# Two transformer blocks with sliding-window, retention, pooling and forget-gate attention mixers

A Trainium2 kernel in raw Bass, and a series of changes to it. Each change is traced through the code, then its result is given.

The kernel streams 218 weight pieces from DRAM through three `raw` buffers. ACT and DVE split each piece into a high and a low float32r part in one of five slots, and every product with such a piece is three PE matmuls over high and low parts. Results collect in eight PSUM banks handed out in rotation by `Banks`, and are evacuated by ACT or DVE into SBUF buffers that are overlaid by phase from `XO`, `HO` and `FO`. One Python program is replayed once for each of the five engines. Each `do` raises its engine's semaphore by one and returns a token, later work waits on such tokens before it reads or overwrites, and generators such as `gates` and `swa_all` are woven together by `interleave`.

## The inputs

The reference program's inputs, by name, type and shape:

~~~text
x: float32 [1, 1024, 1024]
pre_mix_norm: float32 [1, 1024]
w_in: float32 [1, 1024, 5888]
w_ret_out: float32 [1, 1024, 1024]
w_swa_out: float32 [1, 512, 1024]
w_out: float32 [1, 1024, 1024]
sinks: float32 [1, 8]
post_mix_norm: float32 [1, 1024]
pre_mlp_norm: float32 [1, 1024]
w_up: float32 [1, 1024, 4096]
w_down: float32 [1, 4096, 1024]
post_mlp_norm: float32 [1, 1024]
w_in_2: float32 [1, 1024, 2056]
b_f_2: float32 [1, 8]
pool_w_2: float32 [1, 4, 128, 128]
pool_scale_2: float32 [1, 512]
w_out_2: float32 [1, 1024, 1024]
ln1_g_2: float32 [1, 1024]
ln1_b_2: float32 [1, 1024]
w_mlp1_2: float32 [1, 1024, 4096]
w_mlp2_2: float32 [1, 4096, 1024]
ln2_g_2: float32 [1, 1024]
ln2_b_2: float32 [1, 1024]
~~~

## The kernel

This version passes the check below. Parts that the changes do not touch are left out, as marked.

~~~python
from contextlib import ExitStack
import numpy as np
import concourse.bass as bass
from concourse import mybir
F32 = mybir.dt.float32
F32R = mybir.dt.float32r
BF16 = mybir.dt.bfloat16
ACT = mybir.ActivationFunctionType
ALU = mybir.AluOpType
T = 1024
D = 1024
NT = 8
ALPHA = float(2.0 ** 0.25)
EPS = 1e-6
LN_EPS = 1e-5
NEG = -1e30
NPIECES = 218
SLOTS = 5
RAWS = 3
CW = 128 + 128 + 512 + 512 + 4 + 64
def constants():
    c = np.zeros((128, CW), np.float64)
# ... lines 23 to 37 left out
    return c.astype(np.float32), b.reshape(128, 2048).astype(np.float32)
class Engine:
    def __init__(self, sem, e):
        self.sem, self.e, self.count, self.seen = sem, e, 0, {}
    def wait(self, *tokens):
        for t in tokens:
            if t is None:
                continue
            sem, value = t
            if self.seen.get(id(sem), 0) >= value:
                continue
            self.seen[id(sem)] = value
            if self.e is not None:
                self.e.wait_ge(sem, value)
    def do(self, f, *tokens):
        self.wait(*tokens)
        self.count += 1
        if self.e is not None:
            f(self.e).then_inc(self.sem, 1)
        return (self.sem, self.count)
    def run(self, f):
        if self.e is not None:
            f(self.e)
    def now(self):
        return (self.sem, self.count) if self.count else None
class Banks:
    def __init__(self, tensors):
        self.t, self.at, self.freed = tensors, 0, [None] * len(tensors)
    def take(self):
        b = self.at
        self.at = (self.at + 1) % len(self.t)
        return b, self.t[b], self.freed[b]
    def give(self, b, token):
        self.freed[b] = token
class Pipeline:
    def __init__(self, n, *stages):
        self.n, self.stages, self.step = n, stages, 0
    def push(self, *_):
        for lag in reversed(range(len(self.stages))):
            t = self.step - lag
            if 0 <= t < self.n:
                self.stages[lag](t)
        self.step += 1
        if self.step == self.n:
            for _ in range(len(self.stages) - 1):
                self.push()
def interleave(main, side, ratio):
    live = [main, side]
    credit = 0.0
    while live:
        if main in live:
            credit += 1.0
            try:
                next(main)
            except StopIteration:
                live.remove(main)
        else:
            credit += 1e9
        while side in live and credit >= ratio:
            credit -= ratio
            try:
                next(side)
            except StopIteration:
                live.remove(side)
            if main not in live:
                credit = 1e9
def build(nc, wp, x_in, rows, small, cst, swab, poolw, wf, out, sg, cd):
    args = (wp, x_in, rows, small, cst, swab, poolw, wf, out, sg, cd)
    with ExitStack() as ctx:
        bank_t = [ctx.enter_context(nc.psum_tensor(f"bank{i}", [128, 512], F32)) for i in range(8)]
        block = ctx.enter_context(nc.Block())
        made, sems, said = {}, {}, []
        for reg, name in ((block.sync, "sp"), (block.scalar, "act"), (block.vector, "dve"), (block.gpsimd, "pool"),
                          (block.tensor, "pe")):
            @reg
            def _(e, name=name):
                said.append(program(nc, ctx, bank_t, made, sems, name, e, *args))
    assert all(d == said[0] for d in said)
    return said[0]
def program(nc, ctx, bank_t, made, sems, turn, engine, wp, x_in, rows, small, cst, swab, poolw, wf, out, sg, cd):
    base = (nc.sbuf_base + 31) // 32 * 32
    def at(name, kb, shape, dt=F32):
        if name not in made:
            made[name] = nc.alloc_sbuf_tensor_at(name, shape, dt, offset=base + int(kb * 1024))
        return made[name]
    def sem(name):
        if name not in sems:
            sems[name] = ctx.enter_context(nc.semaphore(name))
        return sems[name]
    banks = Banks(bank_t)
    pe, act, dve, pool, sp = (Engine(sem(f"s_{n}"), engine if n == turn else None) for n in ("pe", "act", "dve", "pool", "sp"))
    descs = []
    mark = {}
    XO, WO, RO, HO, CO, FO = 0, 32, 72, 84, 148, 149.625
    X = at("X", XO, [128, NT, D])
    whi = [at(f"whi{i}", WO + 4 * i, [128, 1024], F32R) for i in range(SLOTS)]
    wlo = [at(f"wlo{i}", WO + 20 + 4 * i, [128, 1024], F32R) for i in range(SLOTS)]
    raw = [at(f"raw{i}", RO + 4 * i, [128, 1024]) for i in range(RAWS)]
    ident = at("ident", CO, [128, 128])
    identb = at("identb", CO + 0.5, [128, 128], BF16)
    maskb = at("maskb", CO + 0.75, [128, 128], BF16)
    st = at("st", CO + 1, [128, 160])
    def H(name):
        return at(name + "hi", HO, [128, NT, T], F32R), at(name + "lo", HO + 32, [128, NT, T], F32R)
    def dma(dst, src, s, value, *tokens):
        sp.wait(*tokens)
        sp.run(lambda e: e.dma_start(dst, src).then_inc(s, 16))
        return (s, value)
    loads = {}
    def load(name, dst, src, *tokens):
        s = loads.setdefault(name, [sem("l_" + name), 0])
        s[1] += 16
        return dma(dst, src, s[0], s[1], *tokens)
    raw_sem = [sem(f"raw_{i}") for i in range(RAWS)]
    fetched, split_tok, slot_free = {}, {}, {}
    W = {"cur": 0, "split": 0}
    def fetch(n):
        if n >= NPIECES:
            return
        tokens = split_tok[n - RAWS] if n >= RAWS else ()
        fetched[n] = dma(raw[n % RAWS][:, :], wp[n], raw_sem[n % RAWS], 16 * (n // RAWS + 1), *tokens)
    def split(n):
        r, s = raw[n % RAWS], n % SLOTS
        a = act.do(lambda e: e.activation(whi[s][:, :], r[:, :], ACT.Copy), fetched[n], slot_free.get(n - SLOTS))
        b = dve.do(lambda e: e.tensor_tensor(out=wlo[s][:, :], in0=r[:, :], in1=whi[s][:, :].bitcast(F32),
                                             op=ALU.subtract), a)
        split_tok[n] = (a, b)
        fetch(n + RAWS)
    def ahead(limit):
        while W["split"] < min(limit, NPIECES):
            split(W["split"])
            W["split"] += 1
    def piece(*desc):
        n = W["cur"]
        W["cur"] += 1
        descs.append(desc)
        ahead(n + 1)
        pe.wait(*split_tok[n])
        return n
    def done(n, token):
        slot_free[n] = token
        ahead(n + SLOTS + 1)
    def hl(n):
        return whi[n % SLOTS], wlo[n % SLOTS]
    def mm3(out, sh, sl, mh, ml, first, last):
        pe.run(lambda e: e.matmul(out, sh, mh, start=first, stop=False))
        pe.run(lambda e: e.matmul(out, sh, ml, start=False, stop=False))
        f = lambda e: e.matmul(out, sl, mh, start=False, stop=last)
        if last:
            return pe.do(f)
        pe.run(f)
    def half_product(n, half, hi, lo, evac, *ready):
        wh, wl = hl(n)
        b, P, free = banks.take()
        pe.wait(free, *ready)
        for k in range(8):
            tok = mm3(P[:, :], wh[:, 128 * k:128 * k + 128], wl[:, 128 * k:128 * k + 128],
                      hi[:, k, 512 * half:512 * half + 512], lo[:, k, 512 * half:512 * half + 512], k == 0, k == 7)
            if k == 3:
                yield
        banks.give(b, evac(half, P, tok))
        if half == 1:
            done(n, tok)
        yield
    def feature_major(name, col, hi, lo, evac):
        n = piece("F", name, col)
        for half in range(2):
            yield from half_product(n, half, hi, lo, evac)
    def feature_major_start(name, cols, hi, lo, evacs, ready):
        ns = []
        for half in range(2):
            for c, evac in zip(cols, evacs):
                if half == 0:
                    ns.append(piece("F", name, c))
                run(half_product(ns[cols.index(c)], half, hi, lo, evac, *ready[4 * half + 3]))
    def token_major(name, col, hi, lo, evac):
        ns = [piece("T", name, col, 0), piece("T", name, col, 4)]
        for t in range(NT):
            b, P, free = banks.take()
            pe.wait(free)
            for k in range(8):
                wh, wl = hl(ns[k // 4])
                c = 256 * (k % 4)
                tok = mm3(P[:, 0:256], hi[:, k, 128 * t:128 * t + 128], lo[:, k, 128 * t:128 * t + 128],
                          wh[:, c:c + 256], wl[:, c:c + 256], k == 0, k == 7)
            banks.give(b, evac(t, P, tok))
            if t % 4 == 3:
                if t == 7:
                    for n in ns:
                        done(n, tok)
                yield
    def rows_group(name, ks, stat, acc, first, after=None, seed=None):
        mark["pre"] = pe.now()
        ns = [piece("D", name, k) for k in ks]
        for t in range(NT):
            for c in range(2):
                b, P, free = banks.take()
                pe.wait(free)
                for j, k in enumerate(ks):
                    wh, wl = hl(ns[j])
                    sh, sl = stat(k)
                    tok = mm3(P[:, :], sh[:, 128 * t:128 * t + 128], sl[:, 128 * t:128 * t + 128],
                              wh[:, 512 * c:512 * c + 512], wl[:, 512 * c:512 * c + 512], j == 0, j == len(ks) - 1)
                dst = acc[:, t, 512 * c:512 * c + 512]
                if seed is not None:
                    add, ok = seed(t)
                    a = dve.do(lambda e: e.tensor_tensor(out=dst, in0=P[:, :], in1=add[:, 512 * c:512 * c + 512], op=ALU.add),
                               tok, ok, *first)
                elif first:
                    a = act.do(lambda e, dst=dst, P=P: e.activation(dst, P[:, :], ACT.Copy), tok)
                else:
                    a = dve.do(lambda e, dst=dst, P=P: e.tensor_tensor(out=dst, in0=P[:, :], in1=dst, op=ALU.add),
                               tok, act.now() if c == 0 and t == 0 else None, dve.now())
                banks.give(b, a)
            if t == 7:
                for n in ns:
                    done(n, tok)
            if after is not None:
                after(t, a)
            if t % 2:
                yield
    def run(gen):
        for _ in gen:
            pass
    def transpose_split(src, t, hi, lo, tokens, free=()):
        for q in range(2):
            b, P, f = banks.take()
            pe.wait(f, *tokens)
            for j in range(4):
                k = 4 * q + j
                g = lambda e, j=j, k=k, P=P: e.transpose(P[:, 128 * j:128 * j + 128], src[:, 128 * k:128 * k + 128], ident[:, :])
                if j == 3:
                    tok = pe.do(g)
                else:
                    pe.run(g)
            pv = P[:, :].rearrange("p (j c) -> p j c", j=4)
            oh = hi[:, 4 * q:4 * q + 4, 128 * t:128 * t + 128]
            ol = lo[:, 4 * q:4 * q + 4, 128 * t:128 * t + 128]
            a = act.do(lambda e, oh=oh, pv=pv: e.activation(oh, pv, ACT.Copy), tok, *free)
            d = dve.do(lambda e, oh=oh, ol=ol, pv=pv: e.tensor_tensor(out=ol, in0=pv, in1=oh.bitcast(F32), op=ALU.subtract), a)
            banks.give(b, d)
        return tok, (a, d)
    def rstd(src, dst, scale, eps, *tokens):
        a = dve.do(lambda e: e.tensor_scalar(dst, src, scale, eps, ALU.mult, ALU.add), *tokens)
        a = act.do(lambda e: e.activation(dst, dst, ACT.Sqrt), a)
        return dve.do(lambda e: e.reciprocal(dst, dst), a)
    fetch(0)
    xt = [load(f"x{t}", X[:, t, :], x_in[128 * t:128 * t + 128, :]) for t in range(2)]
    id_ok = load("id", ident[:, :], cst[:, 0:128])
    gb = at("gb0", FO, [128, 1024])
    gb_ok = load("row", gb[:, :], rows[0].partition_broadcast(128))
    fetch(1)
    fetch(2)
    xt += [load(f"x{t}", X[:, t, :], x_in[128 * t:128 * t + 128, :]) for t in range(2, NT)]
    junk = at("junk0", FO + 4, [128, 1024])
    ht = [at(f"ht0{i}", FO + 8 + 4 * i, [128, 1024]) for i in range(2)]
    hhi, hlo = H("h")
    read = [None, None]
    rows_ok = {}
    sq_ok = {}
    def s_square(t):
        sq_ok[t] = act.do(lambda e: e.activation(junk[:, :], X[:, t, :], ACT.Square, accum_out=st[:, t:t + 1]), xt[t], sq_ok.get(t - 1))
    def s_scale(t):
        r = rstd(st[:, t:t + 1], st[:, 8 + t:9 + t], 1.0 / D, EPS, sq_ok[t])
        sq_ok[t] = dve.do(lambda e: e.scalar_tensor_tensor(ht[t % 2][:, :], X[:, t, :], st[:, 8 + t:9 + t], gb[:, :],
                                                           ALU.mult, ALU.mult), r, gb_ok, read[t % 2])
    def s_transpose(t):
        read[t % 2], rows_ok[t] = transpose_split(ht[t % 2], t, hhi, hlo, (sq_ok[t], id_ok))
    start = Pipeline(NT, s_square, s_scale, s_transpose)
    for t in range(NT):
        start.push()
    x_free = sq_ok[7]
    qs = at("qs", FO, [128, 4, T])
    ks = at("ks", FO + 16, [128, T])
    vs = at("vs", FO + 20, [128, NT, 128])
    sbias = at("sbias", FO + 24, [128, 8, 256])
    pt_ = [at(f"p{i}", FO + 32 + 8 * i, [128, 8, 256]) for i in range(2)]
    PT = [at(f"PT{i}", FO + 48 + 2 * i, [128, 512]) for i in range(4)]
    swa = at("swa", FO + 56, [128, 4, T])
    sig = [at(f"sig{i}", XO + 4 * i, [128, T]) for i in range(4)]
    vsT = at("vsT", XO + 16, [128, T])
    sb_ok = load("swab", sbias[:, :, :].rearrange("p h j -> p (h j)"), swab, read[0], read[1], pe.now(), dve.now())
    sink_ok = load("sink", st[:, 16:24], small["sinks"].partition_broadcast(128))
    def scaled_to(dst, scale, *tokens):
        def evac(half, P, tok):
            return act.do(lambda e: e.activation(dst[:, 512 * half:512 * half + 512], P[:, :], ACT.Copy, scale=scale), tok, *tokens)
        return evac
    feature_major_start("q_s", [0, 1, 2, 3], hhi, hlo,
                        [scaled_to(qs[:, m, :], 0.125, pe.now(), dve.now()) for m in range(4)], rows_ok)
    run(feature_major("k_s", 0, hhi, hlo, scaled_to(ks, 1.0)))
    run(feature_major("v_s", 0, hhi, hlo, scaled_to(vsT, 1.0, x_free)))
    vs_in = act.now()
    for q in range(2):
        b, P, f = banks.take()
        pe.wait(f, vs_in)
        for j in range(4):
            t = 4 * q + j
            tok = pe.do(lambda e, j=j, t=t, P=P: e.transpose(P[:, 128 * j:128 * j + 128], vsT[:, 128 * t:128 * t + 128], ident[:, :]))
        vs_ok = dve.do(lambda e, q=q, P=P: e.tensor_copy(vs[:, 4 * q:4 * q + 4, :].rearrange("p a c -> p (a c)"), P[:, :]), tok)
        banks.give(b, vs_ok)
    sig_free = [None] * 4
    gate_ok = {}
    gcount = [0]
    def gate_evac(index):
        i = index % 4
        toks = []
        def evac(half, P, tok):
            v = sig[i][:, 512 * half:512 * half + 512]
            a = act.do(lambda e: e.activation(v, P[:, :], ACT.Tanh, scale=0.5), tok, sig_free[i], x_free)
            p = pool.do(lambda e: e.tensor_scalar(v, v, 0.5, 0.5, ALU.mult, ALU.add), a)
            toks.append(p)
            if half == 1:
                sig_free[i] = gate_ok[index] = load(f"sg{i}", sg[index], sig[i][:, :], *toks)
            return a
        return evac
    def gates(which):
        for index in which:
            yield from feature_major("gate_s" if index < 8 else "gate_r", index % 8, hhi, hlo, gate_evac(index))
    p_free = [None, None]
    PT_free = [None] * 4
    ptn = [0]
    def swa_scores(n):
        p = pt_[n % 2]
        j0 = 128 if n == 0 else 0
        last = None
        for mm in range(2):
            pair = [banks.take(), banks.take()]
            for m in range(2 * mm, 2 * mm + 2):
                for g in range(2):
                    b, P, f = pair[g]
                    pe.wait(f, qs_ok)
                    tok = pe.do(lambda e: e.matmul(
                        P[:, 256 * (m % 2) + j0:256 * (m % 2) + 256], qs[64 * g:64 * g + 64, m, 128 * n:128 * n + 128],
                        ks[64 * g:64 * g + 64, 128 * n - 128 + j0:128 * n + 128], start=True, stop=True))
            for g in range(2):
                b, P, f = pair[g]
                for m in range(2 * mm, 2 * mm + 2):
                    h = 4 * g + m
                    last = dve.do(lambda e: e.tensor_tensor_reduce(
                        out=p[:, h, j0:256], in0=P[:, 256 * (m % 2) + j0:256 * (m % 2) + 256], in1=sbias[:, h, j0:256], scale=1.0,
                        scalar=st[:, 16 + h:17 + h], op0=ALU.add, op1=ALU.max, accum_out=st[:, 24 + h:25 + h]),
                        tok, sb_ok, sink_ok, p_free[n % 2], swa_nm[0])
                banks.give(b, last)
        nm = dve.do(lambda e: e.tensor_scalar(st[:, 32:40], st[:, 24:32], -1.0, None, ALU.mult), last, act.now())
        sk = dve.do(lambda e: e.tensor_tensor(out=st[:, 40:48], in0=st[:, 16:24], in1=st[:, 24:32], op=ALU.subtract), last)
        swa_nm[0] = sk
        for h in range(8):
            ex = act.do(lambda e, h=h: e.activation(p[:, h, j0:256], p[:, h, j0:256], ACT.Exp, bias=st[:, 32 + h:33 + h],
                                                    accum_out=st[:, 48 + h:49 + h]), nm, swa_nm[1])
        es = act.do(lambda e: e.activation(st[:, 40:48], st[:, 40:48], ACT.Exp), sk)
        a = dve.do(lambda e: e.tensor_tensor(out=st[:, 48:56], in0=st[:, 48:56], in1=st[:, 40:48], op=ALU.add), ex, es)
        a = dve.do(lambda e: e.reciprocal(st[:, 48:56], st[:, 48:56]), a)
        for h in range(8):
            a2 = dve.do(lambda e, h=h: e.tensor_scalar(p[:, h, j0:256], p[:, h, j0:256], st[:, 48 + h:49 + h], None, ALU.mult), a)
        swa_nm[1] = a2
        return a2
    swa_nm = [None, None]
    qs_ok = act.now()
    def swa_values(n, ready):
        p = pt_[n % 2]
        jts = [1] if n == 0 else [0, 1]
        ob, O, of = banks.take()
        for g in range(2):
            for jt_ in jts:
                b, P, f = banks.take()
                pe.wait(f, ready)
                for r in range(4):
                    tok = pe.do(lambda e, r=r, P=P: e.transpose(P[:, 128 * r:128 * r + 128],
# ... lines 406 to 408 left out
                a = act.do(lambda e, i=i, P=P: e.activation(PT[i][:, :], P[:, :], ACT.Copy), tok, PT_free[i])
                banks.give(b, a)
                pe.wait(a, of, vs_ok)
                PT_free[i] = pe.do(lambda e, i=i: e.matmul(O[64 * g:64 * g + 64, :], vs[:, n - 1 + jt_, 64 * g:64 * g + 64],
                                                           PT[i][:, :], start=jt_ == jts[0], stop=jt_ == 1))
        p_free[n % 2] = tok
        d = dve.do(lambda e: e.tensor_copy(swa[:, :, 128 * n:128 * n + 128], O[:, :].rearrange("p (r c) -> p r c", r=4)), PT_free[i])
        banks.give(ob, d)
        return d
    def swa_all():
        ready = swa_scores(0)
        yield
        for n in range(8):
            nxt = swa_scores(n + 1) if n < 7 else None
            yield
            swa_values(n, ready)
            ready = nxt
            yield
    interleave(gates(range(16)), swa_all(), 1.8)
    swa_ok = dve.now()
    swa_reads = (pe.now(), act.now(), dve.now())
    ret = at("ret", XO, [128, 8, T])
    rq = [at(f"rq{i}", FO + 4 * i, [128, T]) for i in range(2)]
    rk = [at(f"rk{i}", FO + 8 + 4 * i, [128, T]) for i in range(2)]
    rv = [at(f"rv{i}", FO + 16 + 8 * i, [128, NT, 256]) for i in range(2)]
    rg = at("rg", FO + 32, [128, 2, T])
    ro = at("ro", FO + 40, [128, NT, 256])
    dect = at("dect", FO + 48, [128, 1028])
    rs = [at(f"rs{i}", FO + 52.03125 + i, [128, 256]) for i in range(2)]
# ... lines 438 to 444 left out
    def ret_proj(h):
        i = h % 2
        run_ev = lambda dst, fr: scaled_to(dst, 1.0, fr, *swa_reads)
        yield from feature_major("q_r", h, hhi, hlo, run_ev(rq[i], rfree["q"][i]))
        yield from feature_major("k_r", h, hhi, hlo, run_ev(rk[i], rfree["q"][i]))
        def ev(t, P, tok):
            return act.do(lambda e: e.activation(rv[i][:, t, :], P[:, 0:256], ACT.Copy), tok, rfree["v"][i], *swa_reads)
        yield from token_major("v_r", 256 * h, hhi, hlo, ev)
        rready[h] = act.now()
    def ret_gate(h):
        for m in range(2):
            def ev(half, P, tok, m=m):
                v = rg[:, m, 512 * half:512 * half + 512]
                a = act.do(lambda e: e.activation(v, P[:, :], ACT.Tanh, scale=0.5), tok, rfree["g"], *swa_reads)
                a = pool.do(lambda e: e.tensor_scalar(v, v, 0.5, 0.5, ALU.mult, ALU.add), a)
                return dve.do(lambda e: e.tensor_tensor(out=v, in0=P[:, :], in1=v, op=ALU.mult), a)
            yield from feature_major("g_r", 2 * h + m, hhi, hlo, ev)
        rready["g"] = dve.now()
# ... lines 463 to 531 left out
        def main(h=h):
            yield from ret_gate(h)
            if h < 3:
                yield from ret_proj(h + 1)
# ... lines 536 to 542 left out
    Z = at("Z", FO, [128, 8, T])
# ... lines 544 to 550 left out
    def fetch_gate(n):
        if n < 16:
            gl[n] = load(f"gl{n % 4}", gs[n % 4][:, :], sg[n], gate_ok[n], gs_free[n % 4], *F_free)
# ... lines 554 to 561 left out
    def split_ret(m):
        a = act.do(lambda e, m=m: e.activation(rethi[:, m, :], ret[:, m, :], ACT.Copy), h_dead, ret_ok)
        rt_ok[m] = dve.do(lambda e, m=m: e.tensor_tensor(out=retlo[:, m, :], in0=ret[:, m, :], in1=rethi[:, m, :].bitcast(F32),
                                                         op=ALU.subtract), a)
# ... lines 566 to 621 left out
    def fetch_x(t):
        if t < NT:
            xl[t] = load(f"xl{t % 4}", xs[t % 4][:, :], x_in[128 * t:128 * t + 128, :], *xs_free[t % 4])
# ... lines 625 to 628 left out
    def mix_after(t, tok):
        a = act.do(lambda e: e.activation(hj[:, :], acc[:, t, :], ACT.Square, accum_out=st[:, 0:1]), tok, st_free["j"], swa_dead, dve.now())
        r = rstd(st[:, 0:1], st[:, 1:2], 1.0 / D, EPS, a)
        d = dve.do(lambda e: e.scalar_tensor_tensor(acc[:, t, :], acc[:, t, :], st[:, 1:2], g1[:, :], ALU.mult, ALU.mult), r, row_ok)
        d = pool.do(lambda e: e.tensor_tensor(out=acc[:, t, :], in0=acc[:, t, :], in1=xs[t % 4][:, :], op=ALU.add), d, xl[t])
        xs_free[t % 4] = (d,)
        fetch_x(t + 4)
        a = act.do(lambda e: e.activation(hj[:, :], acc[:, t, :], ACT.Square, accum_out=st[:, 2:3]), d)
        st_free["j"] = a
        r = rstd(st[:, 2:3], st[:, 3:4], 1.0 / D, EPS, a)
        d = dve.do(lambda e: e.scalar_tensor_tensor(hs[:, :], acc[:, t, :], st[:, 3:4], g2[:, :], ALU.mult, ALU.mult), r, st_free["h"])
        st_free["h"], st_free["w"] = transpose_split(hs, t, hhi2, hlo2, (d,), (x_dead[0],))
    x_dead = [None]
    for g in range(4):
        if g == 3:
            x_dead[0] = pe.now()
        run(rows_group("w_out", [2 * g, 2 * g + 1], lambda k: (mp[k // 2][:, k % 2, :], mlo[:, k, :]), acc, g == 0,
                       mix_after if g == 3 else None))
    def mlp(up, down, hi, lo, acc, first_copy, after, free, tag):
        uh = [at(f"uh{tag}{i}", FO + 8 * i, [128, 2, T], F32R) for i in range(2)]
        ul = [at(f"ul{tag}{i}", FO + 16 + 8 * i, [128, 2, T], F32R) for i in range(2)]
# ... lines 650 to 653 left out
        def up_group(G):
            for m in range(2):
                def evac(half, P, tok, m=m):
                    i = count[0] % 2
                    count[0] += 1
                    c = slice(512 * half, 512 * half + 512)
                    a = act.do(lambda e: e.activation(rr[i][:, :], P[:, :], ACT.Relu), tok, lastd[i], *free)
                    p = pool.do(lambda e: e.tensor_tensor(out=uu[i][:, :], in0=rr[i][:, :], in1=rr[i][:, :], op=ALU.mult), a, lastd[i])
                    b = act.do(lambda e: e.activation(uh[G % 2][:, m, c], rr[i][:, :], ACT.Square), a, u_free.get(G - 2))
                    lastd[i] = dve.do(lambda e: e.tensor_tensor(out=ul[G % 2][:, m, c], in0=uu[i][:, :],
                                                                in1=uh[G % 2][:, m, c].bitcast(F32), op=ALU.subtract), p, b)
                    return a
                yield from feature_major(up, 2 * G + m, hi, lo, evac)
            u_ok[G] = dve.now()
        def down_group(G):
            pe.wait(u_ok[G])
            yield from rows_group(down, [2 * G, 2 * G + 1], lambda k: (uh[G % 2][:, k % 2, :], ul[G % 2][:, k % 2, :]), acc,
                                  first_copy and G == 0, after if G == 15 else None)
            u_free[G] = pe.now()
        run(up_group(0))
        for G in range(16):
            if G < 15:
                run(up_group(G + 1))
            run(down_group(G))
    RR = 64
    pe.wait(*st_free["w"])
    acc2 = at("acc2", FO + 32, [128, NT, D])
    ya = at("ya", FO, [128, D])
    yj = at("yj", FO + 4, [128, D])
# ... lines 683 to 685 left out
    def mlp1_after(t, tok):
        if t == 0:
            y_st["row"] = load("row", g3[:, :], rows[3].partition_broadcast(128), mark["pre"])
            y_st["h"] = mark["pre"]
        a = act.do(lambda e: e.activation(yj[:, :], acc2[:, t, :], ACT.Square, accum_out=st[:, 0:1]), tok, y_st["j"], y_st["h"], dve.now())
        y_st["j"] = a
        r = rstd(st[:, 0:1], st[:, 1:2], 1.0 / D, EPS, a)
        d = dve.do(lambda e: e.scalar_tensor_tensor(acc2[:, t, :], acc2[:, t, :], st[:, 1:2], g3[:, :], ALU.mult, ALU.mult), r, y_st["row"])
        d = pool.do(lambda e: e.tensor_tensor(out=acc[:, t, :], in0=acc[:, t, :], in1=acc2[:, t, :], op=ALU.add), d)
        y_st["r"], y_st["w"] = transpose_split(acc[:, t, :], t, yhi, ylo, (d,), (y_st["h"],))
        y_st["x"] = act.do(lambda e: e.activation(acc[:, t, :], acc[:, t, :], ACT.Copy, scale=ALPHA), y_st["r"], y_st["x"])
    free1 = (pe.now(), act.now(), dve.now(), pool.now())
    mlp("w_up", "w_down", hhi2, hlo2, acc2, True, mlp1_after, free1, "a")
    pe.wait(*y_st["w"])
    q2 = at("q2", FO, [128, 4, T])
    k2 = at("k2", FO + 16, [128, 4, T])
    v2 = at("v2", FO + 32, [128, NT, 512])
    u2 = at("u2", FO + 48, [128, 4, T])
    cc = at("cc", FO + 64, [8, T])
    ce = at("ce", FO + 68, [8, T])
    wfr = at("wfr", FO + 72, [128, 64])
    wfh = at("wfh", FO + 72.25, [128, 64], F32R)
# ... lines 708 to 714 left out
    a = dve.do(lambda e: e.tensor_copy(maskb[:, :], rm[:, :]), mk_ok)
    mask_ok = dve.do(lambda e: e.tensor_copy(identb[:, :], ident[:, :]), a)
    a = act.do(lambda e: e.activation(wfh[:, :], wfr[:, :], ACT.Copy), wf_ok)
    wfs = dve.do(lambda e: e.tensor_tensor(out=wfl[:, :], in0=wfr[:, :], in1=wfh[:, :].bitcast(F32), op=ALU.subtract), a)
    for half in range(2):
        c = slice(512 * half, 512 * half + 512)
        b, P, f = banks.take()
        pe.wait(f, wfs)
        for k in range(8):
            tok = mm3(P[0:8, :], wfh[:, 8 * k:8 * k + 8], wfl[:, 8 * k:8 * k + 8], yhi[:, k, c], ylo[:, k, c], k == 0, k == 7)
        a = act.do(lambda e, P=P, c=c: e.activation(cc[:, c], P[0:8, :], ACT.Identity, bias=st[0:8, 94:95]), tok, bf_ok, *freeF)
        banks.give(b, a)
    a1 = act.do(lambda e: e.activation(ce[:, :], cc[:, :], ACT.Abs), a)
    a2 = act.do(lambda e: e.activation(ce[:, :], ce[:, :], ACT.Exp, scale=-1.0), a1)
    a2 = act.do(lambda e: e.activation(ce[:, :], ce[:, :], ACT.Ln, bias=1.0), a2)
    d = dve.do(lambda e: e.tensor_scalar(cc[:, :], cc[:, :], 0.0, None, ALU.min), a1)
    d = dve.do(lambda e: e.tensor_tensor(out=ce[:, :], in0=cc[:, :], in1=ce[:, :], op=ALU.subtract), d, a2)
    one = dve.do(lambda e: e.memset(cc[:, :], 1.0), d)
    d = dve.do(lambda e: e.tensor_tensor_scan(cc[:, :], cc[:, :], ce[:, :], 0.0, ALU.mult, ALU.add), one)
    n_ = dve.do(lambda e: e.tensor_scalar(ce[:, :], cc[:, :], -1.0, None, ALU.mult), d)
    c_st = load("cst_", cd, ce[:, :], n_)
    cT = at("cT", FO + 72.75, [128, 64])
    run(feature_major("u_2", 0, yhi, ylo, scaled_to(u2[:, 0, :], 1.0, *freeF)))
    b, P, f = banks.take()
    pe.wait(f, d)
    for t in range(NT):
        tok = pe.do(lambda e, t=t, P=P: e.transpose(P[:, 8 * t:8 * t + 8], cc[:, 128 * t:128 * t + 128], ident[0:8, 0:8]))
    cT_ok = dve.do(lambda e, P=P: e.tensor_copy(cT[:, :], P[:, 0:64]), tok)
    banks.give(b, cT_ok)
    for m in range(1, 4):
        run(feature_major("u_2", m, yhi, ylo, scaled_to(u2[:, m, :], 1.0, *freeF)))
    u_in = act.now()
    for vh in range(2):
        def ev(t, P, tok, vh=vh):
            return act.do(lambda e: e.activation(v2[:, t, 256 * vh:256 * vh + 256], P[:, 0:256], ACT.Copy), tok, *freeF)
        run(token_major("v_2", 256 * vh, yhi, ylo, ev))
    for m in range(4):
        run(feature_major("q_2", m, yhi, ylo, scaled_to(q2[:, m, :], 0.125, *freeF)))
        run(feature_major("k_2", m, yhi, ylo, scaled_to(k2[:, m, :], 1.0, *freeF)))
    qkv_ok = act.now()
    y_dead = pe.now()
    chi = [at(f"chi{k}", HO + 4 * k, [128, T], F32R) for k in range(6)] + \
          [at("chi6", FO + 16, [128, T], F32R), at("chi7", FO + 24, [128, T], F32R)]
    clo = [at(f"clo{k}", HO + 32 + 4 * k, [128, T], F32R) for k in range(6)] + \
          [at("clo6", FO + 20, [128, T], F32R), at("clo7", FO + 8, [128, T], F32R)]
    pA = at("pA", HO + 24, [128, T])
    pB = at("pB", HO + 28, [128, T])
    pw = at("pw", HO + 20, [128, 4, 128])
    pr = at("pr", HO + 22, [128, 64])
    pw_ok = load("pw", pw[:, :, :], poolw, y_dead)
    pr_ok = load("pr", pr[:, :], cst[:, 1284:1348], y_dead)
    pool_read = None
    cat_ok = {}
    def pool_mixer():
        nonlocal pool_read
        for g, win in enumerate((2, 4, 8, 16)):
# ... lines 771 to 774 left out
            while width < win:
                dst = bufs[i % 2]
                a = pool.do(lambda e, dst=dst, src=src, w=width: e.tensor_tensor(out=dst[:, w:], in0=src[:, w:], in1=src[:, :T - w], op=ALU.add),
                            tok, u_in, pool_read)
                tok = pool.do(lambda e, dst=dst, src=src, w=width: e.tensor_copy(dst[:, 0:w], src[:, 0:w]), a)
                src = dst
                width *= 2
                i += 1
            a = dve.do(lambda e, src=src, g=g: e.tensor_tensor(out=src[:, 0:16], in0=src[:, 0:16], in1=pr[:, 16 * g:16 * g + 16], op=ALU.mult), tok, pr_ok)
            a = dve.do(lambda e, src=src, g=g: e.tensor_tensor(out=src[:, 0:16], in0=src[:, 0:16], in1=u2[:, g, 0:16], op=ALU.subtract), a)
            a = dve.do(lambda e, src=src, g=g, win=win: e.scalar_tensor_tensor(src[:, 16:], src[:, 16:], 1.0 / win, u2[:, g, 16:],
                                                                               ALU.mult, ALU.subtract), a)
            for half in range(2):
                c = slice(512 * half, 512 * half + 512)
                b, P, f = banks.take()
                pe.wait(f, a, pw_ok)
                tok = pe.do(lambda e, P=P, src=src, c=c, g=g: e.matmul(P[:, :], pw[:, g, :], src[:, c], start=True, stop=True))
                s = st[:, 88 + g:89 + g]
                h_ = act.do(lambda e, P=P, c=c, g=g, s=s: e.activation(chi[g][:, c], P[:, :], ACT.Copy, scale=s), tok, ps_ok, y_dead)
                l_ = dve.do(lambda e, P=P, c=c, g=g, s=s: e.scalar_tensor_tensor(clo[g][:, c], P[:, :], s, chi[g][:, c].bitcast(F32),
                                                                                 ALU.mult, ALU.subtract), h_)
# ... lines 796 to 809 left out
    def fetch_nb(h):
        if h < 8:
            nb_ok[h] = load(f"nb{h % 2}", nb[h % 2][:, :], cd[h].partition_broadcast(128), c_st, nb_free[h % 2], cT_ok, *scratch_ok)
# ... lines 813 to 816 left out
    def scores(idx):
# ... lines 818 to 850 left out
        return a, d
    def transposed(idx, ready):
        h, i = items[idx]
        s = sx[idx % 3]
        out_ = []
        for q in range(0, i + 1, 4):
            n = min(4, i + 1 - q)
            b, P, f = banks.take()
            pe.wait(f, ready)
            for j in range(n):
                tok = pe.do(lambda e, j=j, P=P, q=q: e.transpose(P[:, 128 * j:128 * j + 128], s[:, 128 * (q + j):128 * (q + j) + 128], ident[:, :]))
# ... lines 862 to 889 left out
    def pair_out(t, tok):
        for q in range(2):
            b, P, f = banks.take()
            pe.wait(f, tok)
            for j in range(4):
                a = pe.do(lambda e, j=j, P=P, q=q: e.transpose(P[:, 128 * j:128 * j + 128], ao[t][:, 4 * q + j, :], ident[:, :]))
            c = slice(512 * q, 512 * q + 512)
            h_ = act.do(lambda e, P=P, c=c: e.activation(chi[4 + t][:, c], P[:, :], ACT.Copy), a, *scratch_ok)
            l_ = dve.do(lambda e, P=P, c=c: e.tensor_tensor(out=clo[4 + t][:, c], in0=P[:, :], in1=chi[4 + t][:, c].bitcast(F32),
                                                            op=ALU.subtract), h_)
            banks.give(b, l_)
        cat_ok[4 + t] = l_
# ... lines 902 to 919 left out
    ln = {"r": [None, None], "w": None, "x": None}
    def layer_norm(t, tok, dst, gain, bias, row):
        d = tok
        for c in range(2):
            d = dve.do(lambda e, c=c: e.bn_stats(st[:, 24 + 6 * c:30 + 6 * c], acc[:, t, 512 * c:512 * c + 512]), d, dve.now())
        d = dve.do(lambda e: e.bn_aggr(st[:, 36:38], st[:, 24:36]), d)
        r = rstd(st[:, 37:38], st[:, 38:39], 1.0, LN_EPS, d)
        d = dve.do(lambda e: e.tensor_scalar(dst, acc[:, t, :], st[:, 36:37], st[:, 38:39], ALU.subtract, ALU.mult), r)
        d = pool.do(lambda e: e.tensor_tensor(out=dst, in0=dst, in1=gain[:, :], op=ALU.mult), d, row)
        return pool.do(lambda e: e.tensor_tensor(out=dst, in0=dst, in1=bias[:, :], op=ALU.add), d)
    def ln1_after(t, tok):
        x_ = lx[t % 2]
        dve.wait(ln["r"][t % 2], ln["x"])
        d = layer_norm(t, tok, x_[:, :], lg, lb, row_ok)
        r, ln["w"] = transpose_split(x_, t, h2hi, h2lo, (d,), (mark["pre"],))
        ln["r"][t % 2] = r
        ln["x"] = act.do(lambda e: e.activation(acc[:, t, :], x_[:, :], ACT.Copy, scale=ALPHA), d)
# ... lines 937 to 945 left out
    def ln2_after(t, tok):
        d = layer_norm(t, tok, acc[:, t, :], fg, fb, frow)
        outs.append(load("out", out[128 * t:128 * t + 128, :], acc[:, t, :], d))
# ... lines 949 to 980 left out
def kernel(**inputs):
# ... lines 982 to 998 left out
    I = {n: nc.dram_tensor(n, a.shape, F32, kind="ExternalInput").ap() for n, a in arrays.items()}
    I["wp_d"] = nc.dram_tensor("wp_d", (NPIECES, 128, 1024), F32, kind="ExternalInput").ap()
    out = nc.dram_tensor("out_d", (T, D), F32, kind="ExternalOutput").ap()
    sg = nc.dram_tensor("sg_d", (16, 128, T), F32, kind="Internal").ap()
    cd = nc.dram_tensor("cd_d", (8, T), F32, kind="Internal").ap()
# ... lines 1004 to 1009 left out
~~~

## The check

Each version is built for the chip and then run in the instruction-level simulator with its race detector on. The run must end, and the outputs must be finite and agree with the reference within bounds. A version can fail by a data race (a PSUM bank conflict among them), a semaphore race, a deadlock, NaN or inf, wrong values, a read of memory that it has not written, or a refusal by the build. The simulator fills memory that was never written with NaN and refuses most reads of bytes that still belong to an earlier tile.

## Change 1, to the kernel above

~~~diff
--- before.py
+++ after.py
@@ -69,18 +69,6 @@
         return b, self.t[b], self.freed[b]
     def give(self, b, token):
         self.freed[b] = token
-class Pipeline:
-    def __init__(self, n, *stages):
-        self.n, self.stages, self.step = n, stages, 0
-    def push(self, *_):
-        for lag in reversed(range(len(self.stages))):
-            t = self.step - lag
-            if 0 <= t < self.n:
-                self.stages[lag](t)
-        self.step += 1
-        if self.step == self.n:
-            for _ in range(len(self.stages) - 1):
-                self.push()
 def interleave(main, side, ratio):
     live = [main, side]
     credit = 0.0
@@ -128,7 +116,7 @@
     pe, act, dve, pool, sp = (Engine(sem(f"s_{n}"), engine if n == turn else None) for n in ("pe", "act", "dve", "pool", "sp"))
     descs = []
     mark = {}
-    XO, WO, RO, HO, CO, FO = 0, 32, 72, 84, 148, 149.625
+    XO, WO, RO, HO, CO, FO = 0, 32, 72, 84, 148, 149.375
     X = at("X", XO, [128, NT, D])
     whi = [at(f"whi{i}", WO + 4 * i, [128, 1024], F32R) for i in range(SLOTS)]
     wlo = [at(f"wlo{i}", WO + 20 + 4 * i, [128, 1024], F32R) for i in range(SLOTS)]
@@ -136,7 +124,7 @@
     ident = at("ident", CO, [128, 128])
     identb = at("identb", CO + 0.5, [128, 128], BF16)
     maskb = at("maskb", CO + 0.75, [128, 128], BF16)
-    st = at("st", CO + 1, [128, 160])
+    st = at("st", CO + 1, [128, 96])
     def H(name):
         return at(name + "hi", HO, [128, NT, T], F32R), at(name + "lo", HO + 32, [128, NT, T], F32R)
     def dma(dst, src, s, value, *tokens):
@@ -186,30 +174,19 @@
         if last:
             return pe.do(f)
         pe.run(f)
-    def half_product(n, half, hi, lo, evac, *ready):
-        wh, wl = hl(n)
-        b, P, free = banks.take()
-        pe.wait(free, *ready)
-        for k in range(8):
-            tok = mm3(P[:, :], wh[:, 128 * k:128 * k + 128], wl[:, 128 * k:128 * k + 128],
-                      hi[:, k, 512 * half:512 * half + 512], lo[:, k, 512 * half:512 * half + 512], k == 0, k == 7)
-            if k == 3:
-                yield
-        banks.give(b, evac(half, P, tok))
-        if half == 1:
-            done(n, tok)
-        yield
     def feature_major(name, col, hi, lo, evac):
         n = piece("F", name, col)
+        wh, wl = hl(n)
         for half in range(2):
-            yield from half_product(n, half, hi, lo, evac)
-    def feature_major_start(name, cols, hi, lo, evacs, ready):
-        ns = []
-        for half in range(2):
-            for c, evac in zip(cols, evacs):
-                if half == 0:
-                    ns.append(piece("F", name, c))
-                run(half_product(ns[cols.index(c)], half, hi, lo, evac, *ready[4 * half + 3]))
+            b, P, free = banks.take()
+            pe.wait(free)
+            for k in range(8):
+                tok = mm3(P[:, :], wh[:, 128 * k:128 * k + 128], wl[:, 128 * k:128 * k + 128],
+                          hi[:, k, 512 * half:512 * half + 512], lo[:, k, 512 * half:512 * half + 512], k == 0, k == 7)
+            banks.give(b, evac(half, P, tok))
+            if half == 1:
+                done(n, tok)
+            yield
     def token_major(name, col, hi, lo, evac):
         ns = [piece("T", name, col, 0), piece("T", name, col, 4)]
         for t in range(NT):
@@ -226,7 +203,7 @@
                     for n in ns:
                         done(n, tok)
                 yield
-    def rows_group(name, ks, stat, acc, first, after=None, seed=None):
+    def rows_group(name, ks, stat, acc, first, after=None):
         mark["pre"] = pe.now()
         ns = [piece("D", name, k) for k in ks]
         for t in range(NT):
@@ -239,11 +216,7 @@
                     tok = mm3(P[:, :], sh[:, 128 * t:128 * t + 128], sl[:, 128 * t:128 * t + 128],
                               wh[:, 512 * c:512 * c + 512], wl[:, 512 * c:512 * c + 512], j == 0, j == len(ks) - 1)
                 dst = acc[:, t, 512 * c:512 * c + 512]
-                if seed is not None:
-                    add, ok = seed(t)
-                    a = dve.do(lambda e: e.tensor_tensor(out=dst, in0=P[:, :], in1=add[:, 512 * c:512 * c + 512], op=ALU.add),
-                               tok, ok, *first)
-                elif first:
+                if first:
                     a = act.do(lambda e, dst=dst, P=P: e.activation(dst, P[:, :], ACT.Copy), tok)
                 else:
                     a = dve.do(lambda e, dst=dst, P=P: e.tensor_tensor(out=dst, in0=P[:, :], in1=dst, op=ALU.add),
@@ -293,20 +266,15 @@
     ht = [at(f"ht0{i}", FO + 8 + 4 * i, [128, 1024]) for i in range(2)]
     hhi, hlo = H("h")
     read = [None, None]
-    rows_ok = {}
-    sq_ok = {}
-    def s_square(t):
-        sq_ok[t] = act.do(lambda e: e.activation(junk[:, :], X[:, t, :], ACT.Square, accum_out=st[:, t:t + 1]), xt[t], sq_ok.get(t - 1))
-    def s_scale(t):
-        r = rstd(st[:, t:t + 1], st[:, 8 + t:9 + t], 1.0 / D, EPS, sq_ok[t])
-        sq_ok[t] = dve.do(lambda e: e.scalar_tensor_tensor(ht[t % 2][:, :], X[:, t, :], st[:, 8 + t:9 + t], gb[:, :],
-                                                           ALU.mult, ALU.mult), r, gb_ok, read[t % 2])
-    def s_transpose(t):
-        read[t % 2], rows_ok[t] = transpose_split(ht[t % 2], t, hhi, hlo, (sq_ok[t], id_ok))
-    start = Pipeline(NT, s_square, s_scale, s_transpose)
+    jt = None
     for t in range(NT):
-        start.push()
-    x_free = sq_ok[7]
+        jt = act.do(lambda e, t=t: e.activation(junk[:, :], X[:, t, :], ACT.Square, accum_out=st[:, t:t + 1]), xt[t], jt)
+        r = rstd(st[:, t:t + 1], st[:, 8 + t:9 + t], 1.0 / D, EPS, jt)
+        s = dve.do(lambda e, t=t: e.scalar_tensor_tensor(ht[t % 2][:, :], X[:, t, :], st[:, 8 + t:9 + t], gb[:, :],
+                                                         ALU.mult, ALU.mult), r, gb_ok, read[t % 2])
+        read[t % 2], h_ok = transpose_split(ht[t % 2], t, hhi, hlo, (s, id_ok))
+    pe.wait(*h_ok)
+    x_free = s
     qs = at("qs", FO, [128, 4, T])
     ks = at("ks", FO + 16, [128, T])
     vs = at("vs", FO + 20, [128, NT, 128])
@@ -322,8 +290,8 @@
         def evac(half, P, tok):
             return act.do(lambda e: e.activation(dst[:, 512 * half:512 * half + 512], P[:, :], ACT.Copy, scale=scale), tok, *tokens)
         return evac
-    feature_major_start("q_s", [0, 1, 2, 3], hhi, hlo,
-                        [scaled_to(qs[:, m, :], 0.125, pe.now(), dve.now()) for m in range(4)], rows_ok)
+    for m in range(4):
+        run(feature_major("q_s", m, hhi, hlo, scaled_to(qs[:, m, :], 0.125, pe.now(), dve.now())))
     run(feature_major("k_s", 0, hhi, hlo, scaled_to(ks, 1.0)))
     run(feature_major("v_s", 0, hhi, hlo, scaled_to(vsT, 1.0, x_free)))
     vs_in = act.now()
~~~

The change replaces the three-stage `Pipeline` start and `feature_major_start` with plain loops, folds `half_product` into `feature_major`, drops the `seed` path, and shrinks `st` to 96 columns with `FO` lowered to match. Two things are to be checked: whether every row block of `hhi` and `hlo` is written before the `q_s` products read it, and whether every column of `st` in use lies below `FO`.

Each turn of the new loop ends in `transpose_split`, which writes block `t` of `hhi` on ACT and of `hlo` on DVE. It returns `(a, d)` from its second pass, so after `t = 7` `h_ok` names the last ACT write and the last DVE write. `pe.wait(*h_ok)` stands before every `q_s` matmul in the PE's program. Each `do` adds exactly 1 to its engine's semaphore, and the ACT and DVE queues are strict FIFO. Those two counts therefore stand for all eight row blocks.

`st` starts at `CO + 1`, 149 KiB. Its 96 fp32 columns take 384 bytes, 0.375 KiB, so it ends at 149.375, where `gb0` and later `qs` begin. The highest printed columns are `st[:, 88 + g:89 + g]`, at most 91, and `st[0:8, 94:95]`. Column 94 ends at byte 380, below `FO`.

`x_free = s` is the last DVE read of `X`, and each `s` waits through `rstd` for its Square. `sig` and `vsT` are written over `X` only after both.

Verdict: it passes the check.

Result: the version passed the check.

## Change 2, on top of change 1

~~~diff
--- before.py
+++ after.py
@@ -692,10 +692,10 @@
             tok = mm3(P[0:8, :], wfh[:, 8 * k:8 * k + 8], wfl[:, 8 * k:8 * k + 8], yhi[:, k, c], ylo[:, k, c], k == 0, k == 7)
         a = act.do(lambda e, P=P, c=c: e.activation(cc[:, c], P[0:8, :], ACT.Identity, bias=st[0:8, 94:95]), tok, bf_ok, *freeF)
         banks.give(b, a)
-    a1 = act.do(lambda e: e.activation(ce[:, :], cc[:, :], ACT.Abs), a)
-    a2 = act.do(lambda e: e.activation(ce[:, :], ce[:, :], ACT.Exp, scale=-1.0), a1)
+    a2 = act.do(lambda e: e.activation(ce[:, :], cc[:, :], ACT.Abs), a)
+    a2 = act.do(lambda e: e.activation(ce[:, :], ce[:, :], ACT.Exp, scale=-1.0), a2)
     a2 = act.do(lambda e: e.activation(ce[:, :], ce[:, :], ACT.Ln, bias=1.0), a2)
-    d = dve.do(lambda e: e.tensor_scalar(cc[:, :], cc[:, :], 0.0, None, ALU.min), a1)
+    d = dve.do(lambda e: e.tensor_scalar(cc[:, :], cc[:, :], 0.0, None, ALU.min), a)
     d = dve.do(lambda e: e.tensor_tensor(out=ce[:, :], in0=cc[:, :], in1=ce[:, :], op=ALU.subtract), d, a2)
     one = dve.do(lambda e: e.memset(cc[:, :], 1.0), d)
     d = dve.do(lambda e: e.tensor_tensor_scan(cc[:, :], cc[:, :], ce[:, :], 0.0, ALU.mult, ALU.add), one)
~~~

The change makes the `Abs` token reuse the name `a2` and has the in-place `min` on `cc` wait for `a`, the last bias activation, where it waited for the `Abs`. Two things are to be checked: whether the `min` overwrites `cc` only after the `Abs` has read it, and whether the subtract into `ce` starts only after both the `min` and the `Ln` have finished.

After the loop, `a` is the ACT token for the second half of `cc`. The next ACT instruction, `Abs`, waits for `a` and reads all 1024 columns of `cc`. The DVE `min` now waits for the same `a` and writes those 1024 columns in place. `Abs` raises `s_act` by one more when it completes, and the `min` does not wait for that count. Both instructions become ready at the same value of `s_act`, on engines that run in parallel and are ordered only by semaphores. The DVE write of `cc` and the ACT read of `cc` are therefore unordered, which is a data race. Where the `min` arrives first, a positive entry reads as 0, so `Exp` gives 1 and `Ln` gives ln 2 for it.

The subtract waits for `d`, the `min`, and for `a2`, which after three assignments is the `Ln` token. That place holds. Its wait also covers the `Abs`, but it stands after the `min` in the DVE queue and cannot hold the `min` back. The pair on `cc` stays unordered.

Verdict: it fails with a data race.

Result: the version failed with a data race.

~~~text
RaceCondition: Single-core race (core 0)
READ(cc_691) without proper synchronization with prior op WRITE(cc_691) which is DVE instruction #1153, but this READ is only synchronized with DVE instructions through #1152.
Prior Instruction I-5982 : DVE TensorScalarPtr wait:S[s_act]>=720 out=[dt.float32@cc_691_set:[[1024, 8], [1, 1024]]] in=[dt.float32@cc_691_set:[[1024, 8], [1, 1024]], 0] op0=AluOpType.min reverse0=False op1=AluOpType.bypass reverse1=False apply_transpose=False is_tensor_scalar_addr=False is_scalar_tensor_tensor=False is_tensor_tensor_scan=False negate_second_output=False  update:S[s_dve]++1
Current Instruction I-2588 : ACT Activation wait:S[s_act]>=720 out=[dt.float32@ce_692_set:[[1024, 8], [1, 1024]]] in=[dt.float32@cc_691_set:[[1024, 8], [1, 1024]], 0, 1, 0] func=ActivationFunctionType.Abs  update:S[s_act]++1
~~~

## Change 3, on top of change 1

~~~diff
--- before.py
+++ after.py
@@ -174,19 +174,30 @@
         if last:
             return pe.do(f)
         pe.run(f)
+    def half_product(n, half, hi, lo, evac, *ready):
+        wh, wl = hl(n)
+        b, P, free = banks.take()
+        pe.wait(free, *ready)
+        for k in range(8):
+            tok = mm3(P[:, :], wh[:, 128 * k:128 * k + 128], wl[:, 128 * k:128 * k + 128],
+                      hi[:, k, 512 * half:512 * half + 512], lo[:, k, 512 * half:512 * half + 512], k == 0, k == 7)
+            if k == 3:
+                yield
+        banks.give(b, evac(half, P, tok))
+        if half == 1:
+            done(n, tok)
+        yield
     def feature_major(name, col, hi, lo, evac):
         n = piece("F", name, col)
-        wh, wl = hl(n)
         for half in range(2):
-            b, P, free = banks.take()
-            pe.wait(free)
-            for k in range(8):
-                tok = mm3(P[:, :], wh[:, 128 * k:128 * k + 128], wl[:, 128 * k:128 * k + 128],
-                          hi[:, k, 512 * half:512 * half + 512], lo[:, k, 512 * half:512 * half + 512], k == 0, k == 7)
-            banks.give(b, evac(half, P, tok))
-            if half == 1:
-                done(n, tok)
-            yield
+            yield from half_product(n, half, hi, lo, evac)
+    def feature_major_start(name, cols, hi, lo, evacs, ready):
+        ns = []
+        for half in range(2):
+            for c, evac in zip(cols, evacs):
+                if half == 0:
+                    ns.append(piece("F", name, c))
+                run(half_product(ns[cols.index(c)], half, hi, lo, evac, *ready[4 * half + 3]))
     def token_major(name, col, hi, lo, evac):
         ns = [piece("T", name, col, 0), piece("T", name, col, 4)]
         for t in range(NT):
~~~

The change moves the body of `feature_major` into a generator `half_product` that also yields after `k == 3`, and defines `feature_major_start` without calling it. Two things are to be checked: whether a bank taken by `half_product` is left alone by interleaved work until `banks.give`, and whether the `whi` and `wlo` slots of piece `n` keep their contents until the second half's last matmul.

`half_product` holds a bank across one yield, at `k == 3`. In `interleave(gates(range(16)), swa_all(), 1.8)` the credit is below 1.8 before a main step and below 2.8 after it, so at most one side step runs there. A side step takes four banks in `swa_scores`, or one plus up to four in `swa_values`. With eight banks in rotation, five takes after bank `b` reach `b + 5` and never come back to `b`. The side's `start=True` matmuls go to other banks; the Trainium skill's page "PSUM — Partial Sum Buffer" limits what `first_mm` clears to the bank written. The half-built sum survives. The retention code, where `main` runs `ret_gate` and `ret_proj` through the same `feature_major`, is unchanged from the kernel above, which passes with this same `half_product`.

When piece `n` begins, `done(n - 1, tok)` has called `ahead(n + 5)`, so splits reach piece `n + 4`. Slot `n % 5` is next written by `split(n + 5)`. `swa_all` calls neither `piece` nor `done`, so that split comes from `done(n, tok)` after half 1. It waits on `slot_free[n]`, the last matmul's token, and its `wlo` write waits for its `whi` write. PE matmuls complete in program order, so both slots last.

Verdict: it passes the check.

Result: the version passed the check.

## Change 4, on top of change 1

~~~diff
--- before.py
+++ after.py
@@ -328,24 +328,20 @@
         p = pt_[n % 2]
         j0 = 128 if n == 0 else 0
         last = None
-        for mm in range(2):
-            pair = [banks.take(), banks.take()]
-            for m in range(2 * mm, 2 * mm + 2):
-                for g in range(2):
-                    b, P, f = pair[g]
-                    pe.wait(f, qs_ok)
-                    tok = pe.do(lambda e: e.matmul(
-                        P[:, 256 * (m % 2) + j0:256 * (m % 2) + 256], qs[64 * g:64 * g + 64, m, 128 * n:128 * n + 128],
-                        ks[64 * g:64 * g + 64, 128 * n - 128 + j0:128 * n + 128], start=True, stop=True))
+        for m in range(4):
+            b, P, f = banks.take()
+            pe.wait(f, qs_ok)
             for g in range(2):
-                b, P, f = pair[g]
-                for m in range(2 * mm, 2 * mm + 2):
-                    h = 4 * g + m
-                    last = dve.do(lambda e: e.tensor_tensor_reduce(
-                        out=p[:, h, j0:256], in0=P[:, 256 * (m % 2) + j0:256 * (m % 2) + 256], in1=sbias[:, h, j0:256], scale=1.0,
-                        scalar=st[:, 16 + h:17 + h], op0=ALU.add, op1=ALU.max, accum_out=st[:, 24 + h:25 + h]),
-                        tok, sb_ok, sink_ok, p_free[n % 2], swa_nm[0])
-                banks.give(b, last)
+                tok = pe.do(lambda e, g=g, m=m, P=P: e.matmul(
+                    P[:, 256 * g + j0:256 * g + 256], qs[64 * g:64 * g + 64, m, 128 * n:128 * n + 128],
+                    ks[64 * g:64 * g + 64, 128 * n - 128 + j0:128 * n + 128], start=True, stop=True))
+            for g in range(2):
+                h = 4 * g + m
+                last = dve.do(lambda e, g=g, h=h, P=P: e.tensor_tensor_reduce(
+                    out=p[:, h, j0:256], in0=P[:, 256 * g + j0:256 * g + 256], in1=sbias[:, h, j0:256], scale=1.0,
+                    scalar=st[:, 16 + h:17 + h], op0=ALU.add, op1=ALU.max, accum_out=st[:, 24 + h:25 + h]),
+                    tok, sb_ok, sink_ok, p_free[n % 2], swa_nm[0])
+            banks.give(b, last)
         nm = dve.do(lambda e: e.tensor_scalar(st[:, 32:40], st[:, 24:32], -1.0, None, ALU.mult), last, act.now())
         sk = dve.do(lambda e: e.tensor_tensor(out=st[:, 40:48], in0=st[:, 16:24], in1=st[:, 24:32], op=ALU.subtract), last)
         swa_nm[0] = sk
~~~

The change has `swa_scores` take one bank per `m` and place the scores of both `g` halves in it, where each `g` had its own bank holding two `m`. Two things are to be checked: whether matmuls reading different 64-partition halves of `qs` and `ks` never write one bank at the same time, and whether `last` releases each bank only after both heads are read.

For each `m`, one `banks.take()` supplies `P`, and two matmuls write it: `g = 0` contracts over partitions 0 to 63 of `qs` and `ks`, `g = 1` over partitions 64 to 127. At `n = 0`, `j0` is 128, so they write columns 128:256 and 384:512 of the same bank on all 128 partitions. The only wait, `pe.wait(f, qs_ok)`, stands before the first; nothing stands between them. The operands start at partitions 0 and 64, so the two occupy different row tiles of the array, which run concurrently. The Trainium skill's page "PSUM — Partial Sum Buffer" says that different row tiles cannot access one bank at the same time and that software must synchronise them. It gives error 1004 from four fp32 columns up; here there are 128. Disjoint columns do not help. The collision comes at `n = 0`, `m = 0`.

The second place holds: both reductions wait for `tok`, the `g = 1` matmul, and `last` is the later of two instructions on DVE's strict FIFO queue. `banks.give(b, last)` therefore covers both heads, but only after the two writes have met.

Verdict: it fails with a data race.

Result: the version failed with a data race.

~~~text
PsumBankConflict: PSUM bank conflict (core 0): PE WRITE(bank0) and the earlier PE WRITE(bank0) both use PSUM bank 0, partitions 0-31, and nothing orders them: the earlier instruction is PE instruction #409 and engine PE is only synchronized with PE instructions through #352. PSUM collision: two Tensor Engine matmuls from different row tiles (stationary operands at SBUF partitions 0 and 64, tiling mode 64x128) write the same PSUM bank quadrant (partitions 0-127 and 0-127) without ordering. The PE array runs different row tiles of one tiling mode concurrently; on trn2 this is NRT error 1004 (PSUM_COLLISION) at 4 or more fp32 columns per matmul and silently wrong sums at 1-2 columns. Order the two with a semaphore wait, or put them on different banks. (neuron-cc's scheduler fences such pairs, in a pass concourse does not run; Tile serializes the accesses to each PSUM bank.)
[cut]
~~~
